# A change to a kernel

A Trainium2 kernel in raw Bass. Each change is traced through the code before it is run; then its result is given, and at the end why.

## The inputs

From the reference program:

~~~python
D_MODEL = 1024
BATCH = 1
SEQ = 512
DEPTH = 1
CHUNK = 64
POOL_WINDOWS = (2, 4, 8, 16)
POOL_GROUPS = len(POOL_WINDOWS)
D_POOL = D_MODEL // 2
POOL_GC = D_POOL // POOL_GROUPS
RWKV_HEAD = 64
D_RWKV = D_MODEL
RWKV_HEADS = D_RWKV // RWKV_HEAD
D_DECAY_LORA = 64
D_AAA_LORA = 64
D_GATE_LORA = 160
D_FF = 4 * D_MODEL
N_BRANCH = 2
D_SHIFTED = 3 * D_RWKV + D_DECAY_LORA + D_AAA_LORA + D_GATE_LORA
D_IN = D_POOL + D_SHIFTED + N_BRANCH * D_MODEL
SHIFT_SPLITS = (D_RWKV, 2 * D_RWKV, 3 * D_RWKV, 3 * D_RWKV + D_DECAY_LORA,
                3 * D_RWKV + D_DECAY_LORA + D_AAA_LORA)
ALPHA = (2 * DEPTH) ** 0.25
BETA = (8 * DEPTH) ** -0.25
LN_EPS = 1e-5
GN_EPS = 64e-5
kernel_name = "hybrid_pool_rwkv7_adaln_deepnorm"
_drawn_inputs = setup_inputs
def setup_inputs(seed: int = 0) -> dict:
    key = jax.random.key(seed)
    ks = jax.random.split(key, 28)
    L = DEPTH
    def nrm(k, shape, scale):
        return jax.random.normal(k, shape, jnp.float32) * scale
    return {
        "x": nrm(ks[0], (BATCH, SEQ, D_MODEL), 1.0),
        "c": nrm(ks[1], (BATCH, D_MODEL), 1.0),
        "w_ada": nrm(ks[2], (L, D_MODEL, 6 * D_MODEL), 0.5 * D_MODEL ** -0.5),
        "b_ada": nrm(ks[3], (L, 6 * D_MODEL), 0.02),
        "w_in": nrm(ks[4], (L, D_MODEL, D_IN), D_MODEL ** -0.5),
        "mu_shift": jax.random.uniform(ks[5], (L, D_SHIFTED), jnp.float32),
        "pool_mix": nrm(ks[6], (L, POOL_GROUPS, POOL_GC, POOL_GC), POOL_GC ** -0.5),
        "pool_scale": 1.0 + nrm(ks[7], (L, D_POOL), 0.1),
        "w_pool_up": nrm(ks[8], (L, D_POOL, D_MODEL), D_POOL ** -0.5),
        "w0": jax.random.uniform(ks[9], (L, D_RWKV), jnp.float32, -4.0, 1.0),
        "w_decay_up": nrm(ks[10], (L, D_DECAY_LORA, D_RWKV), 0.5 * D_DECAY_LORA ** -0.5),
        "a0": nrm(ks[11], (L, D_RWKV), 0.5),
        "w_aaa_up": nrm(ks[12], (L, D_AAA_LORA, D_RWKV), 0.5 * D_AAA_LORA ** -0.5),
        "w_gate_up": nrm(ks[13], (L, D_GATE_LORA, D_RWKV), D_GATE_LORA ** -0.5),
        "k_k": 0.85 + nrm(ks[14], (L, D_RWKV), 0.05),
        "k_a": 1.0 + nrm(ks[15], (L, D_RWKV), 0.05),
        "r_k": nrm(ks[16], (L, RWKV_HEADS, RWKV_HEAD), 0.1),
        "gn_g": 1.0 + nrm(ks[17], (L, D_RWKV), 0.05),
        "gn_b": nrm(ks[18], (L, D_RWKV), 0.02),
        "w_rwkv_up": nrm(ks[19], (L, D_RWKV, D_MODEL), D_RWKV ** -0.5),
        "w_out": nrm(ks[20], (L, D_MODEL, D_MODEL), BETA * D_MODEL ** -0.5),
        "ln1_g": 1.0 + nrm(ks[21], (L, D_MODEL), 0.05),
        "ln1_b": nrm(ks[22], (L, D_MODEL), 0.02),
        "w_ff1": nrm(ks[23], (L, D_MODEL, D_FF), D_MODEL ** -0.5),
        "w_ff2": nrm(ks[24], (L, D_FF, D_MODEL), BETA * D_FF ** -0.5),
        "ln2_g": 1.0 + nrm(ks[25], (L, D_MODEL), 0.05),
        "ln2_b": nrm(ks[26], (L, D_MODEL), 0.02),
    }
def setup_inputs(seed=0):
    import zlib
    import numpy as np
    out = dict(_drawn_inputs(seed))
    spreads = {}
    factors = {'w_decay_up': 5.059,
     'k_k': 8.0,
     'k_a': 5.424,
     'gn_g': 7.825,
     'gn_b': 28.394,
     'ln1_b': 2.713,
     'ln2_b': 2.806,
     'pool_scale': 3.348}
    for name, (base, spread) in spreads.items():
        noise = np.random.default_rng([zlib.crc32(name.encode()), seed]).standard_normal(out[name].shape)
        drawn = base * np.exp(spread * noise) if base else spread * noise
        out[name] = __import__('jax').numpy.asarray(drawn.astype(out[name].dtype))
    for name, factor in factors.items():
        out[name] = (out[name] * factor).astype(out[name].dtype)
    return out
~~~

## The kernel

This version passes the check below. Parts that the changes do not touch are left out, as marked.

~~~python
import itertools
from contextlib import ExitStack
import concourse.bass as bass
from concourse import mybir
P = 128
ALU = mybir.AluOpType
ACT = mybir.ActivationFunctionType
AX_X = mybir.AxisListType.X
F32 = mybir.dt.float32
F32R = mybir.dt.float32r
def build(nc, x, c, w_ada, b_ada, w_in, mu_shift, pool_mix, pool_scale, w_pool_up, w0, w_decay_up, a0,
          w_aaa_up, w_gate_up, k_k, k_a, r_k, gn_g, gn_b, w_rwkv_up, w_out, ln1_g, ln1_b, w_ff1, w_ff2,
          ln2_g, ln2_b, out):
    S, D = x.shape[1], x.shape[2]
    KT = D // P
# ... lines 16 to 36 left out
    with ctx:
# ... lines 38 to 43 left out
        def sem(name):
            if name not in sems:
                sems[name] = ctx.enter_context(nc.semaphore(name))
            return sems[name]
# ... lines 48 to 52 left out
        h2_hi, = same_place(("h2_hi", [P, KT, S], F32R))
        y = sb("y", [P, KT, S])
        RING = 2
        w_raw = [sb(f"w_raw{s}", [P, KT, P]) for s in range(RING)]
        w_hi = [sb(f"w_hi{s}", [P, KT, P], F32R) for s in range(RING)]
        w_lo = [sb(f"w_lo{s}", [P, KT, P], F32R) for s in range(RING)]
# ... lines 59 to 114 left out
        h2_lo, = same_place(("h2_lo", [P, KT, S], F32R))
# ... lines 116 to 129 left out
        a_hi, a_lo, a_sum = same_place(("a_hi", [P, 7, 2, S // 2], F32R), ("a_lo", [P, 7, 2, S // 2], F32R), ("a_sum", [P, 4, S // 2], F32))
# ... lines 131 to 133 left out
        b_low = [ctx.enter_context(nc.psum_tensor(f"bank{b}", [P, 512], F32)) for b in range(2)]
        pset = [ctx.enter_context(nc.psum_tensor(f"set{s}", [P, 2, 512], F32)) for s in range(3)]
        bank = [b_low[0][:, :], b_low[1][:, :]] + [pset[b // 2][:, b % 2, :] for b in range(6)]
# ... lines 137 to 203 left out
        def wait_made(eng, name, it):
            eng.wait_ge(sem("made"), made_at[name, it])
        def wait_kept(eng, name, it):
            if name in BY_ACT:
                eng.wait_ge(sem("act_kept"), len(BY_ACT) * it + BY_ACT.index(name) + 1)
            else:
                eng.wait_ge(sem("dve_kept"), len(BY_DVE) * it + BY_DVE.index(name) + 1)
        def wait_set_free(eng, name, it):
# ... lines 212 to 217 left out
            if prev == "O":
                eng.wait_ge(sem("o_taken"), of)
            elif prev == "yT":
                eng.wait_ge(sem("y_turned"), 2 * of)
            elif prev == "gate":
                eng.wait_ge(sem("y_ready"), of)
            elif prev == "bonus":
                eng.wait_ge(sem("bonus_taken"), of + 1)
            elif prev == "mod":
                eng.wait_ge(sem("mod2"), of)
            elif prev[:4] == "lora":
                eng.wait_ge(sem("lora_taken"), 2 * (2 * (of + 1) + int(prev[4]) + 1))
            elif prev[:4] == "norm":
                eng.wait_ge(sem("norm_taken"), 2 * (of + 1) + int(prev[4]) + 1)
            elif prev[:3] == "inv":
                eng.wait_ge(sem("inverse_taken"), 2 * (of + 1) + int(prev[3]) + 1)
            else:
                wait_kept(eng, prev, of)
                if prev[:2] == "BR":
                    wait_kept(eng, "LT" + prev[2], of)
                if prev in ("A2T", "A4T", "K"):
                    wait_kept(eng, {"A2T": "A2I", "A4T": "A4I", "K": "KI"}[prev], of)
# ... lines 240 to 264 left out
        FORMS = ("B11", "B21", "T2", "T1", "T3", "B22", "T4")
        NFORM = len(FORMS)
# ... lines 267 to 273 left out
        K_FF = len(srcs)
        DFF = w_ff1.shape[2]
        NU = DFF // (4 * P)
        PER = 4 + NFORM
        K_FORM = K_FF + 4
        srcs += [w_cols(w_ff1, m * P) for m in range(4)] + [None] * NFORM
        SLOT = (2, 0, 1, 3, 2, 0, 1, 3, 2, 0, 1)
# ... lines 281 to 300 left out
        before, seen = [], {}
# ... lines 302 to 312 left out
        ADA_USED = (4, 8, 10, 11, 13, 14, 16, 26)
        def ada_tile(kt):
            return flat_blocks(c1) if kt in (2, 4, 6) else y[:, KT - 2:KT, :].rearrange("p g t -> p (g t)")
        ADA_COUNT = (1, 2, 1, 3, 2, 4, 3, 5)
        def ada_before(kt):
            return (0, 1, 1, 2, 3, 4, 5, 6)[kt]
# ... lines 319 to 346 left out
        for g, at in enumerate(((2, 3), (4, 5, 7), (8, 9, 10, 11), (12, 13, 14, 15, 16))):
            for step, s in enumerate(at):
# ... lines 349 to 357 left out
        def raw_part(k):
            return cut_to(k, w_raw[raw_of[k]])
        def part_of(k, buf):
            return cut_to(k, buf[slot_of(k)])
        def two_by(tile):
            return tile[:, :, :].rearrange("p k n -> p (k n)").rearrange("p (i f) -> p i f", i=2)
        def load_chunk(sp, k):
            if raw_before[k] is not None:
                sp.wait_ge(sem("lo_ready"), raw_before[k] + 1)
            if raw_of[k] == 7:
                sp.wait_ge(sem("w_used"), K_PU[KT - 1] + 1)
            sp.dma_start(raw_part(k), srcs[k]).then_inc(sem(f"w_in{raw_of[k]}"), 16)
        LAST_FORM = dict(B11="T2", B12="T3", B21="T4", B22="B22")
        def load_out(sp, o):
            z, at = o // 4, o % 4
            if o >= 3:
                sp.wait_ge(sem("lo_ready"), K_OUT + o - 3 + 1)
            src = w_out[0, 2 * P * at:2 * P * (at + 1), z * S:(z + 1) * S].rearrange("(i p) f -> p i f", p=P)
            sp.dma_start(two_by(w_raw[3 + o % 3]), src).then_inc(sem(f"w_in{3 + o % 3}"), 16)
        def load_quarter(sp, u, name):
            raw, i, z = QUARTERS[name]
            if u:
                wait_low(sp, 4 + FORMS.index(LAST_FORM[name]), u - 1)
                if name == "B11":
                    sp.wait_ge(sem("summed_late"), u)
            elif name == "B22":
                sp.wait_ge(sem("w_used"), K_PU[KT - 1] + 1)
            else:
                sp.wait_ge(sem("lo_ready"), K_OUT + {"B11": 6, "B12": 7, "B21": 5}[name] + 1)
            src = w_ff2[0, (4 * u + 2 * i) * P:(4 * u + 2 * i + 2) * P, z * S:(z + 1) * S].rearrange("(i p) f -> p i f", p=P)
            sp.dma_start(two_by(w_raw[raw]), src).then_inc(sem(f"w_in{raw}"), 16)
        PRODUCTS = ((0, 4), (2, 0), (5, 4), (4, 6), (1, 4), (6, 6), (3, 4))
        OPENS = (True, True, False, True, False, False, False)
        FREED_BY = (6, None, 0, 5, 2, 3, 4)
        READ_INTO = ((0, 0), (0, 0), (0, 1), (2, 1), (2, 1), (0, 1), (2, 0))
# ... lines 393 to 398 stand in the diff
            for q in range(2):
                if n >= 1:
                    wait_made(sp, f"lora{q}", n - 2)
                cols = slice((2 * n + q) * P, (2 * n + q + 1) * P)
                sp.dma_start(lup[0:DW, q, 0, :], w_decay_up[0, :, cols]).then_inc(sem("lup_in"), 16)
                sp.dma_start(lup[DW:P, q, 0, :], w_aaa_up[0, :, cols]).then_inc(sem("lup_in"), 16)
        def gup_next(sp, n):
            if n >= 1:
                wait_made(sp, "gate", n)
            for q in range(2):
                cols = slice((2 * n + q) * P, (2 * n + q + 1) * P)
                sp.dma_start(lup[:, q, 1, :], w_gate_up[0, 0:P, cols]).then_inc(sem("gup_in"), 16)
                sp.dma_start(lup[DG1 * q:DG1 * (q + 1), q, 2, :], w_gate_up[0, P:DG, cols]).then_inc(sem("gup_in"), 16)
        LO_BY_DVE = (2, 3, 4, 5, 6)
        BACK = ((0, 0, 2), (0, 1, 0), (1, 1, 2), (1, 0, 6))
# ... lines 414 to 427 stand in the diff
                name = name or step
                seen[name] = seen.get(name, 0) + 1
                ins.then_inc(sem(name), 1)
                eng.wait_ge(sem(name), q * per[name] + (base[name] + seen[name]))
            return link
        def rounds_done(counts, per, rounds):
            for name, n in per.items():
                counts[name] = counts.get(name, 0) + n * rounds
        @block.sync
        def _(sp):
            for q in range(2 * KT):
                sec, kt = (1, 0)[q // KT], q % KT
                if q >= NADA:
                    sp.wait_ge(sem("ada_used"), q - NADA + 1)
                sp.dma_start(ada[q % NADA][:, :], w_ada[0, kt * P:(kt + 1) * P, sec * D:(sec + 1) * D]).then_inc(sem(f"ada_in{q % NADA}"), 16)
# ... lines 443 to 476 left out
            for m in (2, 0):
                load_chunk(sp, K_FF + m)
            load_out(sp, 6)
            load_chunk(sp, K_FF + 1)
            load_out(sp, 7)
            load_chunk(sp, K_FF + 3)
            load_quarter(sp, 0, "B22")
            sp.wait_ge(sem("pu_taken"), KT)
            for at, src in enumerate((ln2_g, ln2_b)):
# ... lines 486 to 499 left out
        def _(pool):
            counts = {}
            def link(ins, name=None):
                key = name or "pool_step"
                counts[key] = counts.get(key, 0) + 1
                ins.then_inc(sem(key), 1)
                pool.wait_ge(sem(key), counts[key])
# ... lines 507 to 543 left out
            def split_lo(k):
                pool.wait_ge(sem("hi_ready"), k + 1)
                link(pool.tensor_tensor(part_of(k, w_lo), raw_part(k), part_of(k, w_hi).bitcast(F32), ALU.subtract), "lo_ready")
            for k in range(5):
                split_lo(k)
            def over_tokens(dc):
                return dc[:, :, :, :].rearrange("p h g c -> p (h g c)").unsqueeze(2).to_broadcast([P, 16, C])
            def y_low(m):
                pool.wait_ge(sem("y_hi_ready"), m + 1)
                link(pool.tensor_tensor(y_lo[:, m, :], y[:, m, :], y_hi[:, m, :].bitcast(F32), ALU.subtract), "y_lo_ready")
            def slot(it, s):
# ... lines 555 to 571 left out
                if splitting(it, s) is not None:
                    split_lo(splitting(it, s))
# ... lines 574 to 576 left out
            for m in (PAIRS - 2, PAIRS - 1):
                y_low(m)
            for k in range(K_UP, K_FF + 2):
                split_lo(k)
            for half in range(2):
                for f in range(half, KT, half + 1):
                    pool.wait_ge(sem("h2_f32"), KT * half + f + 1)
# ... lines 584 to 602 stand in the diff
                    low_part(link, m, 1, units)
                last_sum(link, 1, units)
                for m in forms:
                    low_part(link, m, 1, units)
            per = {"lo_ready": 6, "summed_late": 1}
            with pool.Fori(0, NU - 2) as q:
                unit_lows(loop_link(pool, counts, q, per, "pool_step"), q, (7, 8, 9, 10))
# ... lines 610 to 616 left out
        def _(act):
            counts = {}
            def link(ins, name=None):
                key = name or "act_step"
                counts[key] = counts.get(key, 0) + 1
                ins.then_inc(sem(key), 1)
                act.wait_ge(sem(key), counts[key])
            def split_hi(k):
                if K_OUT <= k < K_FF:
                    act.wait_ge(sem("scaled"), k - K_OUT + 1)
# ... lines 627 to 633 stand in the diff
                        act.wait_ge(sem(f"w_in{QUARTERS[form][0]}"), 16 * (OUT_USES[QUARTERS[form][0]] + 1))
                else:
                    act.wait_ge(sem(f"w_in{raw_of[k]}"), 16 * uses[k])
                if before[k] is not None:
                    act.wait_ge(sem("w_used"), before[k] + 1)
                link(act.activation(part_of(k, w_hi), raw_part(k), ACT.Copy), "hi_ready")
                assert counts["hi_ready"] == k + 1
            def shift_first(k, dst, mucol, rows=P):
                act.wait_ge(sem("w_used"), k + 1)
# ... lines 643 to 657 left out
            for k in range(2):
                split_hi(k)
# ... lines 660 to 666 left out
            for k in (2, 3):
                split_hi(k)
            for k, (dst, mucol, rows) in enumerate(((xwa, 24, P), (xg0, 25, P), (xg1, 26, DG1))):
                if k == 2:
                    split_hi(4)
# ... lines 672 to 677 left out
            def keep(tile, name, it):
                wait_made(act, name, it)
                link(act.activation(by_half(tile), psum_flat(set_of(name)), ACT.Copy), "act_kept")
                assert counts["act_kept"] == len(BY_ACT) * it + BY_ACT.index(name) + 1
            def keep_pair(x, z, name, it):
                wait_made(act, name, it)
                link(act.activation(two_halves(x, z, int(name[2])), psum_pair(set_of(name)), ACT.Copy), "act_kept")
                assert counts["act_kept"] == len(BY_ACT) * it + BY_ACT.index(name) + 1
            def keep_first(tile, h, it):
# ... lines 687 to 689 left out
                assert counts["act_kept"] == len(BY_ACT) * it + BY_ACT.index(f"LT{h}") + 1
# ... lines 691 to 737 left out
            def gate_tanh(n, m):
                k = (K_GP, K_GR)[m][n]
                act.wait_ge(sem("w_used"), k + 1)
# ... lines 741 to 747 left out
            def load_ada(it, kt):
                tile = KT * it + kt
                if it or ada_before(kt):
                    act.wait_ge(sem("ada2_used"), KT * it + ada_before(kt))
                if kt == 2:
                    wait_made(act, "D1", it)
                act.dma_start(ada_tile(kt), w_ada[0, (tile % KT) * P:(tile % KT + 1) * P, (2 + it) * D:(3 + it) * D]).then_inc(sem(f"ada2_in{int(kt in (2, 4, 6))}"), 16)
            def slot(it, s):
# ... lines 756 to 768 left out
                elif k is not None and k < K_GATE:
                    g = k - NCHUNK
                    act.wait_ge(sem("w_used"), k + 1)
# ... lines 772 to 874 left out
            def high_raw(link, n):
                i = n % 2
                if n % 4 < 2:
                    link(act.activation(a_hi[:, 0, i, :], left[:, i, 0:S // 2], ACT.Copy), "a_hi")
                else:
                    link(act.activation(a_hi[:, 2:4, i, :], halves(right(n)), ACT.Copy), "a_hi")
            def high_sums(link, n, units=0):
                i = n % 2
                act.wait_ge(sem("a_summed"), units * 4 + (n + 1))
                if n % 4 < 2:
                    link(act.activation(a_hi[:, 1, i, :], a_sum[:, 0, :], ACT.Copy), "a_hi")
                else:
                    link(act.activation(a_hi[:, 4:7, i, :], a_sum[:, 1:4, :], ACT.Copy), "a_hi")
# ... lines 888 to 892 left out
            split_hi(K_UP)
# ... lines 894 to 897 left out
            split_hi(K_UP + 1)
            for g in range(2, GP):
                pool_scaled(g)
            split_hi(K_UP + 2)
            split_hi(K_RU[0] + 3)
            split_hi(K_PU[0] + 3)
            mixed_hi(0)
            for n in range(1, KT):
                if n + 3 < KT:
                    gate_tanh(n + 3, 0)
                    split_hi(K_GP[n + 3] + 3)
                    gate_tanh(n + 3, 1)
                    split_hi(K_GR[n + 3] + 3)
# ... lines 911 to 913 left out
                split_hi(K_RU[n] + 3)
# ... lines 915 to 918 left out
                split_hi(K_PU[n] + 3)
# ... lines 920 to 922 left out
            for o in range(3, NOUT):
                split_hi(K_OUT + o)
            for m in range(2):
                split_hi(K_FF + m)
# ... lines 927 to 933 left out
            def h2_high(half, f):
                act.wait_ge(sem("h2_f32"), KT * half + f + 1)
                link(act.activation(h2_hi[:, f, of_half(half)], h2_f32(half, f), ACT.Copy), "h2_hi")
            def residual(half, f):
                act.wait_ge(sem("h2_f32"), KT * half + f // 2 * 2 + 2)
                link(act.activation(res[:, f, of_half(half)], turned_x(half, f), ACT.Identity, scale=small[:, f:f + 1], bias=small[:, 8 + f:9 + f]),
                     "res_ready")
# ... lines 941 to 948 left out
            for f in range(1, 4):
                h2_high(0, f)
                residual(0, f - 1)
# ... lines 952 to 957 left out
            residual(0, 3)
            for f in range(KT):
                h2_high(1, f)
                if f % 2 == 1:
                    residual(0, 4 + f // 2)
                if f == 5:
                    split_hi(K_FF + 2)
            split_hi(K_FF + 3)
            def relu_of(link, m, q, base):
                act.wait_ge(sem("w_used"), q * PER + (base * PER + K_FF + m + 1))
                link(act.activation(f2[:, :], bank[m][:, :], ACT.Relu), "relu")
# ... lines 969 to 996 stand in the diff
            def split_again(link, m, q, base):
                if m < 4:
                    act.wait_ge(sem(f"w_in{CHUNK_RAW[m]}"), q * 16 + 16 * (uses[K_FF + m] + base))
                else:
                    form = FORMS[m - 4]
                    if form in SUMS:
                        act.wait_ge(sem("summed"), q * NSUM + (NSUM * base + SUMS.index(form) + 1))
                    elif form == "T4":
                        act.wait_ge(sem("summed_late"), q + (base + 1))
                    else:
                        act.wait_ge(sem(f"w_in{QUARTERS[form][0]}"), q * 16 + 16 * (OUT_USES[QUARTERS[form][0]] + 1 + base))
                act.wait_ge(sem("w_used"), q * PER + (base * PER + K_FF + BEFORE[m] + 1))
                raw = w_raw[CHUNK_RAW[m] if m < 4 else FORM_RAW[FORMS[m - 4]]]
                link(act.activation(w_hi[SLOT[m]][:, :, :], raw[:, :, :], ACT.Copy), "hi_ready")
            def unit(link, q):
                for m in range(4):
                    split_again(link, m, q, 1)
                for m in range(4):
                    if m == 1:
                        split_again(link, 4 + m, q, 1)
                    relu_of(link, m, q, 1)
                    high_raw(link, 4 + m)
                    high_sums(link, 4 + m, q)
                    if m != 1:
                        split_again(link, 4 + m, q, 1)
                for m in range(8, PER):
                    split_again(link, m, q, 1)
            per = {"hi_ready": PER, "relu": 4, "hidden_raw": 4, "a_hi": 8}
# ... lines 1025 to 1028 left out
            def out_tokens(at):
                half, z, first = BACK[at]
                act.wait_ge(sem("turned_back"), at + 1)
                for row in range(2):
                    link(act.activation(xt2[:, 2 * half + row, z * S:(z + 1) * S], bank[first + row], ACT.Copy), "out_tokens")
# ... lines 1034 to 1040 left out
        def _(dve):
            counts = {}
            def link(ins, name=None):
                key = name or "dve_step"
                counts[key] = counts.get(key, 0) + 1
                ins.then_inc(sem(key), 1)
                dve.wait_ge(sem(key), counts[key])
            dve.wait_ge(sem("c_turned"), 1)
            link(dve.tensor_copy(derived[:, CCOL:CCOL + KT], bank[0][:, 2 * P:2 * P + KT]), "c_cols")
# ... lines 1050 to 1052 left out
            def parameters():
                dve.wait_ge(sem("param_cols"), 1)
                turned = [bank[0][:, tab * P:(tab + 1) * P] for tab in range(2)]
# ... lines 1056 to 1063 left out
            for q in range(2 * KT):
                kt, half = q % KT, q // KT
# ... lines 1066 to 1068 left out
                if kt == 0:
                    link(dve.tensor_scalar(acc[:, half, :], ada[q % NADA][:, :], der(CS), None, ALU.mult), "ada_used")
                else:
                    link(dve.scalar_tensor_tensor(out=acc[:, half, :], in0=ada[q % NADA][:, :], scalar=der(CS + kt),
                                                  in1=acc[:, half, :], op0=ALU.mult, op1=ALU.add), "ada_used")
            dve.wait_ge(sem("mod_done"), 1)
            link(dve.scalar_tensor_tensor(out=mod[:, 8:16], in0=bank[1][:, 0:8], scalar=1.0, in1=params[:, 8:16], op0=ALU.add, op1=ALU.add),
                 "mod_ready")
            link(dve.tensor_tensor(mod[:, 0:8], bank[1][:, 8:16], params[:, 0:8], ALU.add), "mod_ready")
            link(dve.scalar_tensor_tensor(out=derived[:, NSH:NSH + 8], in0=bank[1][:, 8:16], scalar=-1.0, in1=params[:, 0:8], op0=ALU.mult,
                                          op1=ALU.subtract), "mod_ready")
# ... lines 1080 to 1185 left out
            def slot(it, s):
# ... lines 1187 to 1317 left out
                if work and s in ADA_USED:
                    kt = ADA_USED.index(s)
                    total = ada_sum(it)
                    dve.wait_ge(sem(f"ada2_in{int(kt in (2, 4, 6))}"), 16 * (ADA_COUNT[kt] + (3 if kt in (2, 4, 6) else 5) * it))
                    if kt == 0:
                        link(dve.tensor_scalar(total, ada_tile(kt), der(CS), None, ALU.mult), "ada2_used")
                    else:
                        link(dve.scalar_tensor_tensor(out=total, in0=ada_tile(kt), scalar=der(CS + kt), in1=total,
# ... lines 1326 to 1336 left out
            for g in range(GP):
                dve.wait_ge(sem("mp_hi_ready"), g + 1)
                link(dve.tensor_tensor(mp_lo[:, g, :], lnv[:, :], mp_hi[:, g, :].bitcast(F32), ALU.subtract), "mp_ready")
            def a_sums(link, n, part=None):
                i = n % 2
                x0, x1 = left[:, i, 0:S // 2], left[:, i, S // 2:S]
                if n % 4 < 2:
                    link(dve.tensor_tensor(a_sum[:, 0, :], x0, x1, ALU.subtract), "a_summed")
                    return
                if part != 1:
                    link(dve.tensor_tensor(a_sum[:, 1, :], x1, right(n)[:, S // 2:S], ALU.add))
                    link(dve.tensor_tensor(a_sum[:, 2, :], a_sum[:, 1, :], x0, ALU.subtract))
                if part != 0:
# ... lines 1350 to 1363 stand in the diff
                    link(dve.tensor_tensor(a_lo[:, 4:7, i, :], a_sum[:, 1:4, :], a_hi[:, 4:7, i, :].bitcast(F32), ALU.subtract), "a_low")
            def lows(link, n, units=0):
                a_sums(link, n)
                low_raw(link, n, units)
                low_sums(link, n, units)
            def last_lows(link, n, unit, units=0):
                a_sums(link, n, 0)
                low_raw(link, n, units)
                a_sums(link, n, 1)
                take(link, unit, 0, 0, units)
                low_sums(link, n, units)
                take(link, unit, 0, 1, units)
            def low_tile(link, m, unit, units=0):
                dve.wait_ge(sem("hi_ready"), units * PER + (K_FF + PER * unit + m + 1))
                raw, slot = w_raw[CHUNK_RAW[m] if m < 4 else FORM_RAW[FORMS[m - 4]]], SLOT[m]
                link(dve.tensor_tensor(w_lo[slot][:, :, :], raw[:, :, :], w_hi[slot][:, :, :].bitcast(F32), ALU.subtract), "lo_by_dve")
            def summed(link, name, unit, units=0):
                def made(form):
                    return w_raw[FORM_RAW[form]][:, :, :]
                b12 = w_raw[QUARTERS["B12"][0]][:, :, :]
                if name == "T1":
                    loaded("B11", unit, units)
                    loaded("B12", unit, units)
                    if unit:
                        wait_low(dve, 4 + FORMS.index("T1"), unit - 1, units)
                    link(dve.tensor_tensor(made("T1"), b12, made("B11"), ALU.subtract), "summed")
                elif name == "T3":
                    loaded("B22", unit, units)
                    link(dve.tensor_tensor(made("T3"), made("B22"), b12, ALU.subtract), "summed")
                elif name == "T2":
                    link(dve.tensor_tensor(made("T2"), made("B22"), made("T1"), ALU.subtract), "summed")
# ... lines 1395 to 1402 left out
            def wait_half(unit, place, row, units=0):
                if row == 0:
                    dve.wait_ge(sem("half_made"), units * NFORM + (NFORM * unit + place + 1))
                else:
                    dve.wait_ge(sem("w_used"), units * PER + (K_FORM + unit * PER + place + 1))
            def take(link, unit, at, row, units=0, sequence=PLAIN):
                wait_half(unit, sequence.index(at), row, units)
                half, z = READ_INTO[at][0] // 2, READ_INTO[at][1]
                tokens = slice(half * S // 2, (half + 1) * S // 2)
                for b in range(2):
                    f = 4 * z + 2 * row + b
                    product = bank[PRODUCTS[at][1] + row][:, b * S // 2:(b + 1) * S // 2]
# ... lines 1415 to 1430 left out
            def take_out(j, z):
                if j < TB - 1:
                    dve.wait_ge(sem("out_made"), (TB - 1) * z + j + 1)
                else:
                    dve.wait_ge(sem("w_used"), K_OUT + 4 * z + 4)
                link(dve.tensor_tensor(part(j, z), bank[OUT_BANKS[z][j]], part(j, z), ALU.add), "out_taken")
                statistics(j, z)
            for n in range(KT):
                gate = G[:, 2 * (n % 4):2 * (n % 4) + 2, :]
                dve.wait_ge(sem("gated"), 2 * n + 2)
                dve.wait_ge(sem("w_used"), K_RU[n] + 1)
                link(dve.scalar_tensor_tensor(out=f2[:, :], in0=gate[:, 1, :], scalar=1.0, in1=bank[2 + n % 2], op0=ALU.add, op1=ALU.mult), "ru_taken")
                dve.wait_ge(sem("w_used"), K_PU[n] + 1)
                link(dve.scalar_tensor_tensor(out=f1[:, :], in0=gate[:, 0, :], scalar=1.0, in1=bank[6 + n % 2], op0=ALU.add, op1=ALU.mult), "pu_taken")
                link(dve.tensor_tensor(f1[:, :], f1[:, :], f2[:, :], ALU.add), "mix_sum")
                dve.wait_ge(sem("mixed_hi"), n + 1)
                link(dve.tensor_tensor(mix_lo[:, n, :], f1[:, :], mix_hi[:, n, :].bitcast(F32), ALU.subtract), "mixed")
# ... lines 1448 to 1456 left out
            def normalise(j):
                link(dve.tensor_scalar(xrows[:, j, :], xrows[:, j, :], small[:, 20 + 2 * j:21 + 2 * j], small[:, 36 + j:37 + j],
                                       ALU.subtract, ALU.mult), "x_hat_by_dve")
# ... lines 1460 to 1486 left out
            columns(1, 0)
            normalise(3)
            modulated(0, 6)
            modulated(0, 7)
            for f in range(KT):
                modulated(1, f)
                if f % 2 == 1:
# ... lines 1494 to 1519 stand in the diff
                low_tile(link, 2, 1, units)
                low_tile(link, 3, 1, units)
                summed(link, "T1", 1, units)
                summed(link, "T3", 1, units)
                for m in range(4):
                    if m == 1:
                        low_tile(link, 5, 1, units)
                    dve.wait_ge(sem("hidden_raw"), units * 4 + (4 + m + 1))
                    if m < 3:
                        lows(link, 4 + m, units)
                    else:
                        last_lows(link, 4 + m, 1, units)
                    if m == 0:
                        low_tile(link, 4, 1, units)
                        summed(link, "T2", 1, units)
                    if m == 2:
                        low_tile(link, 6, 1, units)
            per = {"summed": NSUM, "a_summed": 4, "a_low": 8, "lo_by_dve": 5, "taken": 2 * NFORM, "dve_step": 4 + 2 * NFORM}
# ... lines 1538 to 1543 left out
            def turned_statistics(at):
                half, z, first = BACK[at]
                for row in range(2):
# ... lines 1547 to 1551 left out
                    link(dve.bn_stats(stat[:, 2 * j + z, :], bank[first + row] if half else xt2[:, j, z * S:(z + 1) * S]))
            def gain(j):
                mean = small[:, 20 + 2 * j:21 + 2 * j]
                if j < 2:
                    link(dve.scalar_tensor_tensor(out=xt2[:, j, :], in0=xt2[:, j, :], scalar=mean, in1=ln_rows[:, 0, :],
                                                  op0=ALU.subtract, op1=ALU.mult))
                    return
                for half, z, first in BACK[2:]:
                    columns_of = slice(z * S, (z + 1) * S)
                    link(dve.scalar_tensor_tensor(out=xt2[:, j, columns_of], in0=bank[first + j % 2], scalar=mean, in1=ln_rows[:, 0, columns_of],
                                                  op0=ALU.subtract, op1=ALU.mult))
# ... lines 1563 to 1591 left out
        def _(pe):
            pe.wait_ge(sem("ident_ready"), 1)
            pe.wait_ge(sem("c_in"), 16)
            pe.transpose(bank[0][:, 2 * P:2 * P + KT], crow[:, :], ident[0:KT, 0:KT]).then_inc(sem("c_turned"), 1)
            pe.wait_ge(sem("params_in"), 16 * 15)
            pe.wait_ge(sem("c_cols"), 1)
            for tab in range(2):
                mm = pe.transpose(bank[0][:, tab * P:(tab + 1) * P], ptab[:, tab, :], ident[:, :])
            mm.then_inc(sem("param_cols"), 1)
            pe.wait_ge(sem("ones_ready"), 1)
            for half in range(2):
                pe.wait_ge(sem("ada_used"), KT * (half + 1))
                for f in range(KT):
                    mm = pe.matmul(bank[1][:, 8 * half + f:8 * half + f + 1], acc[:, half, f * P:(f + 1) * P],
# ... lines 1606 to 1619 left out
            def terms_of(k, m):
                kt, term = m // 3, m % 3
                w, hx = ((w_hi, h_hi), (w_hi, h_lo), (w_lo, h_hi))[term]
                width = srcs[k].shape[2]
                return in_bank(k)[0:width, :], w[slot_of(k)][:, kt, 0:width], hx[:, kt, :]
            def first_chunk_part(k, f, term):
                o, w, hx = terms_of(k, 3 * f + term)
                mm = pe.matmul(o, w, hx, start=(f, term) == (0, 0), stop=(f, term) == (KT - 1, 1))
                if (f, term) == (KT - 1, 1):
                    mm.then_inc(sem("w_used"), 1)
            LAG = 2
            for f in range(KT + LAG):
                if f < KT:
                    pe.wait_ge(sem("h_hi_ready"), f + 1)
                    pe.wait_ge(sem("lo_ready"), 1)
                    first_chunk_part(0, f, 0)
                    first_chunk_part(0, f, 2)
                if f >= LAG:
                    pe.wait_ge(sem("lo_ready"), 2)
# ... lines 1639 to 1646 left out
            for k in range(2, 5):
                pe.wait_ge(sem("hi_ready"), k + 1)
# ... lines 1649 to 1651 left out
                for at, m in enumerate(by_term):
                    if at == 2 * KT:
                        pe.wait_ge(sem("lo_ready"), k + 1)
                    o, w, hx = terms_of(k, m)
                    mm = pe.matmul(o, w, hx, start=(at == 0), stop=(at == 3 * KT - 1))
                mm.then_inc(sem("w_used"), 1)
            pieces_done = [0]
            def gemm_piece():
                k, part = 5 + pieces_done[0] // 6, pieces_done[0] % 6
                pieces_done[0] += 1
                if part == 0:
                    pe.wait_ge(sem("lo_ready"), k + 1)
# ... lines 1664 to 1669 left out
                for m in range(4 * part, 4 * part + 4):
                    o, w, hx = terms_of(k, m)
                    mm = pe.matmul(o, w, hx, start=(m == 0), stop=(m == 3 * KT - 1))
                if part == 5:
                    mm.then_inc(sem("w_used"), 1)
# ... lines 1675 to 1934 left out
            def product(k, o, hi, lo, free, ready=None, more=0):
                kts = srcs[k].shape[1]
                pe.wait_ge(sem("lo_ready"), more + (k + 1))
# ... lines 1938 to 1944 left out
                mm.then_inc(sem("w_used"), 1)
# ... lines 1946 to 1950 left out
            def rwkv_up(n):
                product(K_RU[n], bank[2 + n % 2], y_hi, y_lo, taken("ru_taken", n - 1),
                        (lambda kt: pe.wait_ge(sem("y_lo_ready"), kt + 1)) if n == 0 else None)
            def pool_up(n):
                product(K_PU[n], bank[6 + n % 2], mp_hi, mp_lo, taken("pu_taken", n - 1),
                        (lambda kt: pe.wait_ge(sem("mp_ready"), kt + 1)) if n == 0 else None)
            def mix_pool(g):
# ... lines 1958 to 1960 left out
                pe.matmul(bank[4 + g % 2], wmix[:, g, :], UP[g][:, :], start=True, stop=True).then_inc(sem("pool_mixed"), 1)
# ... lines 1962 to 1975 left out
            def quarters(unit, free, units=0, last=False):
                sequence = LAST if last else PLAIN
                for place, at in enumerate(sequence):
                    form, first = PRODUCTS[at]
                    wait_low(pe, 4 + (LOWS_LAST if last else PLAIN)[at], unit, units)
                    w = [two_by(half[SLOT[4 + at]]) for half in (w_hi, w_lo)]
                    for row in range(2):
# ... lines 1983 to 1986 left out
                        for b in range(2):
                            to = bank[first + row][:, b * S // 2:(b + 1) * S // 2]
                            columns = slice((2 * row + b) * P, (2 * row + b + 1) * P)
                            for i in range(2):
                                if row == 0 and b == 0:
                                    pe.wait_ge(sem("a_low"), units * 8 + (8 * unit + A_READY[form][i]))
# ... lines 1993 to 2004 left out
                    mm.then_inc(sem("w_used"), 1)
# ... lines 2006 to 2017 left out
            for o in range(NOUT - 2):
# ... lines 2019 to 2023 left out
                pe.wait_ge(sem("lo_ready"), k + 1)
                if z == 0:
                    pe.wait_ge(sem("mixed"), 2 * at + 2)
                wh, wl = two_by(w_hi[slot_of(k)]), two_by(w_lo[slot_of(k)])
                for j in range(TB):
                    for i in range(2):
                        for m, (a, w) in enumerate(((mix_hi, wh), (mix_lo, wh), (mix_hi, wl))):
                            mm = pe.matmul(bank[OUT_BANKS[z][j]], a[:, 2 * at + i, j * P:(j + 1) * P], w[:, i, :],
# ... lines 2032 to 2034 left out
                mm.then_inc(sem("w_used"), 1)
# ... lines 2036 to 2044 left out
            for o in (NOUT - 2, NOUT - 1):
                pe.wait_ge(sem("lo_ready"), K_OUT + o + 1)
            for j in range(TB):
                for o in (NOUT - 2, NOUT - 1):
                    k, at = K_OUT + o, o % 4
                    wh, wl = two_by(w_hi[slot_of(k)]), two_by(w_lo[slot_of(k)])
                    for i in range(2):
# ... lines 2052 to 2054 left out
                        for m, (a, w) in enumerate(((mix_hi, wh), (mix_lo, wh), (mix_hi, wl))):
                            mm = pe.matmul(bank[OUT_BANKS[1][j]], a[:, 2 * at + i, j * P:(j + 1) * P], w[:, i, :],
                                           start=False, stop=o == NOUT - 1 and i == 1 and m == 2)
                    if j == TB - 1:
                        mm.then_inc(sem("w_used"), 1)
# ... lines 2060 to 2063 left out
            def first_two(half, f):
# ... lines 2065 to 2067 left out
                elif f % 2 == 0:
# ... lines 2069 to 2071 left out
                for n in range(2):
                    k = K_FF + n
                    if (half, f) == (0, 0):
                        pe.wait_ge(sem("lo_ready"), k + 1)
                    for m, (w, hx) in enumerate(((w_hi, h2_hi), (w_hi, h2_lo), (w_lo, h2_hi))):
                        mm = pe.matmul(bank[n][:, columns], w[slot_of(k)][:, f, :], hx[:, f, columns], start=(half, f, m) == (0, 0, 0),
                                       stop=(f == KT - 1 and m == 2), skip_group_check=True)
                    if (half, f) == (1, KT - 1):
                        mm.then_inc(sem("w_used"), 1)
# ... lines 2081 to 2088 left out
            pe.wait_ge(sem("res_ready"), 4)
            turn_x_hat(1, 4)
            for f in range(KT):
                first_two(1, f)
            def hidden_chunk(m, units, base):
                slot = SLOT[m]
                wait_low(pe, m, base, units)
                for kt in range(KT):
                    for at, (w, hx) in enumerate(((w_hi, h2_hi), (w_hi, h2_lo), (w_lo, h2_hi))):
                        mm = pe.matmul(bank[m][:, :], w[slot][:, kt, :], hx[:, kt, :], start=(kt == 0 and at == 0),
                                       stop=(kt == KT - 1 and at == 2))
# ... lines 2100 to 2114 stand in the diff
                        pe.wait_ge(sem("res_ready"), KT + 2 + 2 * row)
                    elif unit == 0 and at == 3:
                        pe.wait_ge(sem("res_ready"), 2 * KT)
                    elif unit and at in (0, 3):
                        pe.wait_ge(sem("taken"), units * (2 * NFORM) + (2 * NFORM * (unit - 1) + 2 * (6, 0, 0, 5)[at] + row + 1))
                    elif at == 1:
                        pe.wait_ge(sem("relu"), units * 4 + (4 * base + row + 1))
# ... lines 2122 to 2124 left out
            def next_unit(q, last=False):
                for m in range(4):
# ... lines 2127 to 2130 left out
                    hidden_chunk(m, q, 1)
# ... lines 2132 to 2139 left out
def kernel(**inputs):
# ... lines 2141 to 2150 left out
    for i, (shape, dtype) in enumerate(_OUTS):
# ... lines 2152 to 2157 left out
~~~

## The check

Each version is built for the chip and then run in the instruction-level simulator with its race detector on. The run must end, and the outputs must be finite and agree with the reference within bounds. A version can fail by a data race, a semaphore race, a deadlock, NaN or inf, wrong values, a read of memory that it has not written, or a refusal by the build. The simulator fills memory that was never written with NaN and refuses most reads of bytes that still belong to an earlier tile.

## Change 1, to the kernel above

~~~diff
--- before.py
+++ after.py
@@ -393,6 +393,8 @@
         FIRST_READ = (0, 2, 3, 6)
         OUT_BANKS = ((4, 5, 0, 1), (2, 3, 6, 7))
         SUMS = ("T1", "T3", "T2")
+        FIRST_HIGHS = ((1, 3), (2, 4))
+        FIRST_SUMS = ("T1", "T2", "T3")
         NSUM = len(SUMS)
         A_READY = ((1, 3), (2, 4), (5, 7), (5, 7), (6, 8), (6, 8), (6, 8))
         def lup_next(sp, n):
@@ -414,14 +416,16 @@
         PLAIN, LAST = (0, 1, 2, 3, 4, 5, 6), (0, 1, 2, 3, 5, 4, 6)
         LOWS_LAST = LAST
         def wait_low(eng, m, unit, units=0):
-            if m in LO_BY_DVE and (unit or m > 3):
+            if (m, unit) == (3, 0):
+                eng.wait_ge(sem("chunk_3_lo"), 1)
+            elif m in LO_BY_DVE and (unit or m > 3):
                 eng.wait_ge(sem("lo_by_dve"), units * 5 + (5 * unit + m - 3))
             elif unit == 0 and m < 4:
                 eng.wait_ge(sem("lo_ready"), K_FF + m + 1)
             elif m < 4:
-                eng.wait_ge(sem("lo_ready"), units * 6 + (K_FF + 4 + 6 * (unit - 1) + 4 + m + 1))
+                eng.wait_ge(sem("lo_ready"), units * 6 + (K_FF + 3 + 6 * (unit - 1) + 4 + m + 1))
             else:
-                eng.wait_ge(sem("lo_ready"), units * 6 + (K_FF + 4 + 6 * unit + m - 7 + 1))
+                eng.wait_ge(sem("lo_ready"), units * 6 + (K_FF + 3 + 6 * unit + m - 7 + 1))
         def loop_link(eng, counts, q, per, step):
             base, seen = {name: counts.get(name, 0) for name in per}, {}
             def link(ins, name=None):
@@ -584,19 +588,19 @@
                     pool.wait_ge(sem("h2_hi"), KT * half + f + 1)
                     link(pool.tensor_tensor(h2_lo[:, f, of_half(half)], h2_f32(half, f), h2_hi[:, f, of_half(half)].bitcast(F32), ALU.subtract),
                          "h2_lo_by_pool")
-            for k in (K_FF + 2, K_FF + 3):
-                split_lo(k)
+            split_lo(K_FF + 2)
             def low_part(link, m, unit, units=0):
                 pool.wait_ge(sem("hi_ready"), units * PER + (K_FF + PER * unit + m + 1))
                 raw = w_raw[CHUNK_RAW[m] if m < 4 else FORM_RAW[FORMS[m - 4]]]
                 link(pool.tensor_tensor(w_lo[SLOT[m]][:, :, :], raw[:, :, :], w_hi[SLOT[m]][:, :, :].bitcast(F32), ALU.subtract), "lo_ready")
             def last_sum(link, unit, units=0):
-                pool.wait_ge(sem("summed"), units * NSUM + (NSUM * unit + SUMS.index("T2") + 1))
+                pool.wait_ge(sem("summed"), units * NSUM + (NSUM * unit + (SUMS if unit else FIRST_SUMS).index("T2") + 1))
                 wait_low(pool, 4 + FORMS.index("B21"), unit, units)
                 t4 = w_raw[FORM_RAW["T4"]][:, :, :]
                 link(pool.tensor_tensor(t4, t4, w_raw[FORM_RAW["T2"]][:, :, :], ALU.subtract), "summed_late")
+            low_part(link, 7, 0)
             last_sum(link, 0)
-            for m in range(7, PER):
+            for m in range(8, PER):
                 low_part(link, m, 0)
             def unit_lows(link, units, forms):
                 for m in (0, 1):
@@ -627,7 +631,7 @@
                 elif srcs[k] is None:
                     form = FORMS[k - K_FORM]
                     if form in SUMS:
-                        act.wait_ge(sem("summed"), SUMS.index(form) + 1)
+                        act.wait_ge(sem("summed"), FIRST_SUMS.index(form) + 1)
                     elif form == "T4":
                         act.wait_ge(sem("summed_late"), 1)
                     else:
@@ -969,28 +973,26 @@
                 if base:
                     act.wait_ge(sem("a_low"), q * 8 + 8 * base)
                 link(act.activation(left[:, m, :] if m < 2 else right(m), f2[:, :], ACT.Square), "hidden_raw")
-            relu_of(link, 0, 0, 0)
-            high_raw(link, 0)
+            split_hi(K_FORM)
+            for m in range(2):
+                relu_of(link, m, 0, 0)
+                high_raw(link, m)
+            high_sums(link, 0)
             residual(1, 4)
-            high_sums(link, 0)
-            split_hi(K_FORM)
-            split_hi(K_FORM + 1)
-            relu_of(link, 1, 0, 0)
-            high_raw(link, 1)
             residual(1, 5)
             high_sums(link, 1)
+            split_hi(K_FORM + 1)
             relu_of(link, 2, 0, 0)
             high_raw(link, 2)
+            split_hi(K_FORM + 2)
+            high_sums(link, 2)
             residual(1, 6)
             residual(1, 7)
-            high_sums(link, 2)
-            split_hi(K_FORM + 2)
             relu_of(link, 3, 0, 0)
             high_raw(link, 3)
-            residual(1, 0)
             high_sums(link, 3)
             split_hi(K_FORM + 3)
-            for f in range(1, 4):
+            for f in range(4):
                 residual(1, f)
             for m in range(8, PER):
                 split_hi(K_FF + m)
@@ -1350,14 +1352,14 @@
                     link(dve.tensor_tensor(a_sum[:, 3, :], right(n)[:, 0:S // 2], a_sum[:, 2, :], ALU.subtract), "a_summed")
             def low_raw(link, n, units=0):
                 i = n % 2
-                dve.wait_ge(sem("a_hi"), units * 8 + (2 * n + 1))
+                dve.wait_ge(sem("a_hi"), units * 8 + (FIRST_HIGHS[n][0] if n < 2 else 2 * n + 1))
                 if n % 4 < 2:
                     link(dve.tensor_tensor(a_lo[:, 0, i, :], left[:, i, 0:S // 2], a_hi[:, 0, i, :].bitcast(F32), ALU.subtract), "a_low")
                 else:
                     link(dve.tensor_tensor(a_lo[:, 2:4, i, :], halves(right(n)), a_hi[:, 2:4, i, :].bitcast(F32), ALU.subtract), "a_low")
             def low_sums(link, n, units=0):
                 i = n % 2
-                dve.wait_ge(sem("a_hi"), units * 8 + (2 * n + 2))
+                dve.wait_ge(sem("a_hi"), units * 8 + (FIRST_HIGHS[n][1] if n < 2 else 2 * n + 2))
                 if n % 4 < 2:
                     link(dve.tensor_tensor(a_lo[:, 1, i, :], a_sum[:, 0, :], a_hi[:, 1, i, :].bitcast(F32), ALU.subtract), "a_low")
                 else:
@@ -1494,26 +1496,26 @@
                     dve.wait_ge(sem("h2_hi"), KT + f)
                     link(dve.tensor_tensor(h2_lo[:, f - 1, of_half(1)], h2_f32(1, f - 1), h2_hi[:, f - 1, of_half(1)].bitcast(F32),
                                            ALU.subtract), "h2_lo_by_dve")
-            for name in ("T1", "T3"):
-                summed(link, name, 0)
+            summed(link, "T1", 0)
+            dve.wait_ge(sem("hi_ready"), K_FF + 3 + 1)
+            link(dve.tensor_tensor(part_of(K_FF + 3, w_lo), raw_part(K_FF + 3), part_of(K_FF + 3, w_hi).bitcast(F32), ALU.subtract), "chunk_3_lo")
+            low_tile(link, 4, 0)
             def takes(link, unit, units=0):
                 for at in range(1, NFORM):
                     for row in range(2):
                         take(link, unit, at, row, units)
-            for m in range(4):
-                if m == 1:
-                    low_tile(link, 5, 0)
+            for m in range(2):
                 dve.wait_ge(sem("hidden_raw"), m + 1)
-                if m < 3:
-                    lows(link, m)
-                else:
-                    dve.wait_ge(sem("res_ready"), KT)
-                    last_lows(link, m, 0)
-                if m == 0:
-                    low_tile(link, 4, 0)
-                    summed(link, "T2", 0)
-                if m == 2:
-                    low_tile(link, 6, 0)
+                lows(link, m)
+            summed(link, "T2", 0)
+            low_tile(link, 5, 0)
+            dve.wait_ge(sem("hidden_raw"), 3)
+            lows(link, 2)
+            low_tile(link, 6, 0)
+            dve.wait_ge(sem("hidden_raw"), 4)
+            dve.wait_ge(sem("res_ready"), KT)
+            last_lows(link, 3, 0)
+            summed(link, "T3", 0)
             dve.wait_ge(sem("res_ready"), 2 * KT)
             takes(link, 0)
             def unit_sums(link, units):
@@ -2100,15 +2102,15 @@
                 mm.then_inc(sem("w_used"), 1)
             pe.wait_ge(sem("h2_f32"), KT)
             pe.wait_ge(sem("res_ready"), KT)
-            pe.wait_ge(sem("hi_ready"), K_FF + 3)
-            terms = [(w_hi, h2_hi), (w_hi, h2_lo), (w_lo, h2_hi)]
-            for at, (w, hx) in enumerate(terms):
-                if at == 2:
-                    wait_low(pe, 2, 0)
-                for kt in range(KT):
-                    mm = pe.matmul(bank[2][:, :], w[SLOT[2]][:, kt, :], hx[:, kt, :], start=(at == 0 and kt == 0), stop=(at == 2 and kt == KT - 1))
-            mm.then_inc(sem("w_used"), 1)
-            hidden_chunk(3, 0, 0)
+            for m in (2, 3):
+                pe.wait_ge(sem("hi_ready"), K_FF + m + 1)
+                for at, (w, hx) in enumerate(((w_hi, h2_hi), (w_hi, h2_lo), (w_lo, h2_hi))):
+                    if at == 2:
+                        wait_low(pe, m, 0)
+                    for kt in range(KT):
+                        mm = pe.matmul(bank[m][:, :], w[SLOT[m]][:, kt, :], hx[:, kt, :], start=(at == 0 and kt == 0),
+                                       stop=(at == 2 and kt == KT - 1))
+                mm.then_inc(sem("w_used"), 1)
             def ff_free(unit, units, base):
                 def free(at, row):
                     if unit == 0 and at == 0:
~~~

### Trace

1. The diff in order.
   - Constants: adds `FIRST_HIGHS` and `FIRST_SUMS = ("T1", "T2", "T3")`.
   - `wait_low`: new semaphore `chunk_3_lo` for (m, unit) = (3, 0); `lo_ready` bases drop from K_FF+4 to K_FF+3.
   - Pool: drops `split_lo(K_FF + 3)`, takes `low_part(link, 7, 0)` before `last_sum`, and indexes `summed` by `FIRST_SUMS` in unit 0.
   - Activation engine: `split_hi` uses `FIRST_SUMS`; the first unit's relu, `a_hi`, `hi_ready` and `res_ready` steps are reordered.
   - `low_raw`/`low_sums`: `a_hi` counts for n < 2 come from `FIRST_HIGHS`.
   - Vector engine, first unit: T1, chunk 3 low into `w_lo`, low tile 4, lows 0 and 1, T2, low tile 5, lows 2, low tile 6, last lows 3, T3.
   - PE: chunks 2 and 3 both run term by term into banks 2 and 3.

2. `lo_ready` counts. `split_lo(K_FF + 2)` brings the count to K_FF+3. `low_part` of 7, 8, 9, 10 gives K_FF+4 to K_FF+7, and the formula gives K_FF+3+m-7+1, which is K_FF+4 for m=7 and K_FF+7 for m=10. Unit 1, m=0: K_FF+3+0+4+0+1 = K_FF+8, the next increment. Six per later unit is unchanged, so middle and last trips follow. Could `chunk_3_lo` be met by a later unit? With unit 0 the old branch ignored `units` too, and PE's `hidden_chunk(m, q, 1)` uses unit 1. Loads in the left-out sync lines cannot be seen. The printed counts agree.

3. Chunk 3 low on the vector engine. It waits `hi_ready` K_FF+4, so `w_hi` is written and the raw has been loaded (`split_hi` waits on its `w_in`). It writes `w_lo` slot 3, whose earlier PE reader `split_hi` waited out through `before`. PE reads it after `wait_low(pe, 3, 0)`, which is `chunk_3_lo` ≥ 1. Pool's m=7 rewrites slot 3 only after `hi_ready` K_FF+8, and that split waits for chunk 3's `w_used`. SLOT[3] = SLOT[7] = 3. Closed.

4. `lo_by_dve`: the order 4, 5, 6 remains, giving 1, 2, 3, as m-3 asks. Unit 1 then starts at 5+2-3 = 4. Closed.

5. `a_hi` counts. Activation order is raw 0 (1), raw 1 (2), sums 0 (3), sums 1 (4), raw 2 (5), sums 2 (6), raw 3 (7), sums 3 (8). `FIRST_HIGHS` asks 1 and 3 for n=0, 2 and 4 for n=1. n=2 asks 5 and 6; n=3 asks 7 and 8. Is `a_sum[:, 0, :]` overwritten by `a_sums(1)` before `high_sums(0)` reads it? `low_sums(0)` waits `a_hi` ≥ 3 first, so no. Later units start at n=4, outside `n < 2`.

6. Does a cycle arise? `split_hi(K_FORM)` (B11, slot 2) waits for chunk 0's `w_used`, given by `first_two`. Low tile 4 then proceeds. T2 needs lows 0 and 1, whose `a_hi` 1 to 4 precede `split_hi(K_FORM + 2)`, the activation wait on `summed` ≥ 2. `split_hi(K_FORM + 1)` is also ahead, so low tile 5 gets `hi_ready` K_FF+6. `high_sums(2)` waits `a_summed` 3, made after low tile 5. Low tile 6 waits K_FF+7, issued already.

7. Last lows 3: `a_hi` 7 from `high_raw(3)`, then `a_summed` 4. Product 0 row 0 needs low tile 4, `a_low` 1 and 3, and `res_ready` KT+2, reached by residuals (1,4) and (1,5). T3 follows `take` row 1, which needs only product 0. T1's high is `split_hi(K_FORM + 3)`, before residuals (1,0) to (1,3). Pool's m=7 low waits K_FF+8, then T4 waits T2 and low tile 5. T3's high waits `summed` 3 only after those. No cycle shows.

8. `res_ready` order is 4, 5, 6, 7, 0, 1, 2, 3 as before, so KT+2+2*row and 2*KT mean the same residuals. PE's new chunk loop waits for each `hi_ready` and each low before its term; `start` occurs once per bank. `w_used` still rises chunk 2, then chunk 3. Closed.

9. In-place raws. `LAST_FORM` frees B11's raw after "T2" and B12's after "T3", which suggests T2 sits in B11's raw and T3 in B12's; the `FORM_RAW` line is left out. T2 follows low tile 4, which reads B11 for the last time after its high. T3 follows T1, the other reader of B12. Moving T3 to the end therefore overwrites nothing still needed.

10. Who guarantees the inputs of each sum? In `summed`, T1 runs `loaded("B11", unit, units)` and `loaded("B12", unit, units)`. T3 runs `loaded("B22", unit, units)` and then `made("B22")` minus `b12`. T2 is only `link(dve.tensor_tensor(made("T2"), made("B22"), made("T1"), ALU.subtract), "summed")`: it reads B22 with no wait. Earlier, `for name in ("T1", "T3")` ran T3 first, so T3's wait covered T2; `unit_sums` still has T1, T3, T2. In the new first unit T2 comes before T3.

11. Does some other wait cover B22 by then? The vector engine's earlier waits here are B11 and B12, `hi_ready` up to K_FF+5, `hidden_raw` 1 and 2, and `a_hi` up to 4. The `hi_ready` wait carries the activation engine's wait on B11's `w_in`. The activation engine's B22 wait belongs to `split_hi(K_FF + 9)`, far later. Pool reads T2 after `summed`; PE does not read raw tiles. B22 is loaded by `sp.dma_start(two_by(w_raw[raw]), src).then_inc(sem(f"w_in{raw}"), 16)`, called as `load_quarter(sp, 0, "B22")`, in a raw of its own.

12. Could another quarter's arrival on the same issuing engine imply B22's? The Trainium skill's DMA page says completion is not FIFO per issuing engine and that only the full semaphore count shows that a DMA's data has landed. So B11 or B12 complete is not taken here as showing that B22 is. The DMA write to B22's raw and T2's read have no ordering edge. The lines after the T2 branch are left out, but a wait placed there would come after the read.

13. Effect. In time the transfer, issued much earlier, has probably landed, so values may be right and no NaN appears; the missing order still stands on every schedule. Counting and slot checks elsewhere closed. The single fault found is T2's unguarded read of B22 in unit 0, lost when T3 moved behind it. The forecast is that the race detector reports the B22 load against that subtraction; the remaining doubt is a covering wait among left-out lines.

Verdict before the run: it fails with a data race (chance of passing: 9 in 100).

### Result

The version passed the check. It also gave the right result on a Trainium2 chip.

## Why change 1 passed

A near version read memory that it had not written, or went out of bounds:

~~~text
RuntimeError: Attempt to read data for sbuf tensor a_hi (id: 97) accessed memory that's potentially conflicting with
  - mix_hi (line 39, 
~~~

From that version to this one:

~~~diff
--- before.py
+++ after.py
@@ -394,4 +394,5 @@
         OUT_BANKS = ((4, 5, 0, 1), (2, 3, 6, 7))
         SUMS = ("T1", "T3", "T2")
+        FIRST_HIGHS = ((1, 3), (2, 4))
         FIRST_SUMS = ("T1", "T2", "T3")
         NSUM = len(SUMS)
@@ -1352,5 +1353,5 @@
             def low_raw(link, n, units=0):
                 i = n % 2
-                dve.wait_ge(sem("a_hi"), units * 8 + (2 * n + 1))
+                dve.wait_ge(sem("a_hi"), units * 8 + (FIRST_HIGHS[n][0] if n < 2 else 2 * n + 1))
                 if n % 4 < 2:
                     link(dve.tensor_tensor(a_lo[:, 0, i, :], left[:, i, 0:S // 2], a_hi[:, 0, i, :].bitcast(F32), ALU.subtract), "a_low")
@@ -1359,5 +1360,5 @@
             def low_sums(link, n, units=0):
                 i = n % 2
-                dve.wait_ge(sem("a_hi"), units * 8 + (2 * n + 2))
+                dve.wait_ge(sem("a_hi"), units * 8 + (FIRST_HIGHS[n][1] if n < 2 else 2 * n + 2))
                 if n % 4 < 2:
                     link(dve.tensor_tensor(a_lo[:, 1, i, :], a_sum[:, 0, :], a_hi[:, 1, i, :].bitcast(F32), ALU.subtract), "a_low")
~~~

The new order of high parts could most easily have broken the counted waits on `a_hi`. The first unit now issues raw 0, raw 1, sums 0, sums 1, so their counts are 1, 2, 3, 4. `FIRST_HIGHS = ((1, 3), (2, 4))` asks exactly those for n = 0 and 1. Counts 5 to 8 for n = 2 and 3 still match `2 * n + 1` and `2 * n + 2`, and unit 1 starts at n = 4.

The near version kept `2 * n + 2`. `low_sums` for n = 0 then waited for 2, which raw 1 meets, and read `a_hi[:, 1, 0, :]` before sums 0 had written it. Its message names `a_hi` read against `mix_hi`. That wait is the only one that the repair makes later, so the refused read is that one, of bytes still `mix_hi`'s. The old `low_raw` counts, 1 and 3, were late enough.

The `lo_ready` (one fewer before unit 0's forms, six per unit), `chunk_3_lo` and `summed` counts agree with the new issue orders. T2's printed branch has no wait for B22. The run reported no race for that load. The counting rule comes from the code, the refused read from the message.

The trace in hindsight. Steps 12 and 13 went wrong. Steps 10 and 11 read the T2 branch and the printed waits correctly, but step 12 said that the B22 load and T2's read "have no ordering edge", which the printed lines cannot show, and step 13 claimed "the missing order still stands on every schedule". That made the lack of a visible wait into a certain race.

Step 12 applied its own reading of the DMA page's completion rule to forecast the checker's report, without asking whether the load is ordered otherwise. The printed facts were weaker: B22 is loaded early, after `K_PU[KT - 1] + 1`, and the printed waits of B11 and B12 are on later `lo_ready` counts. They show a probable early arrival, not a certain report. The passing version still has T2 before T3 in unit 0.

Steps 2 to 9 recount correctly. Step 5 closed the place where the near version failed, by asking 3 rather than 2, though it did not rank that as the riskiest access.

To carry over. When one engine's increments of a shared semaphore are reordered, recount each consumer's threshold against the new sequence, since the old number may be met by a different write. A wait not found in the printed lines supports a suspicion, not a race on every schedule.
